# A change to a kernel

A Trainium2 kernel in raw Bass. Each change is traced through the code before it is run; then its result is given, and at the end why.

## The inputs

From the reference program:

~~~python
D_MODEL = 1024
BATCH = 1
SEQ = 1024
DEPTH = 2
CHUNK = 64
EXPAND = 2
D_INNER = EXPAND * D_MODEL
POOL_WINDOWS = (2, 4, 8, 16)
N_POOL_GROUPS = len(POOL_WINDOWS)
POOL_GROUP = D_INNER // N_POOL_GROUPS
HGRN_HEAD_DIM = 128
HGRN_HEADS = D_INNER // HGRN_HEAD_DIM
N_MIXERS = 2
N_POOL_LAYERS = (DEPTH + 1) // 2
N_HGRN_LAYERS = DEPTH // 2
EPS = 1e-6
DEPTH_2 = 1
N_MEM = 256
HEAD_DIM = 64
ATT_HEADS = 4
ATT_WIDTH = ATT_HEADS * HEAD_DIM
CONV_WIDTH = 384
CONV_KERNEL = 31
CONV_PAD = CONV_KERNEL // 2
RWKV_HEADS = 6
RWKV_WIDTH = RWKV_HEADS * HEAD_DIM
MIX_WIDTH = ATT_WIDTH + CONV_WIDTH + RWKV_WIDTH
DECAY_RANK = 64
ICLR_RANK = 64
GATE_RANK = 128
RWKV_PROJ = 3 * RWKV_WIDTH + 2 * DECAY_RANK + 2 * ICLR_RANK + GATE_RANK
IN_PROJ = ATT_WIDTH + 2 * CONV_WIDTH + RWKV_PROJ
N_EXPERTS = 16
EXPERT_FF = 1024
CAPACITY_FACTOR = 2
NORM_EPS = 1e-6
LN_EPS = 1e-5
GN_EPS = 64e-5
L2_EPS = 1e-12
DECAY_SCALE = 0.606531
_drawn_inputs = setup_inputs
def setup_inputs(seed=0):
    out = dict(first_inputs(seed))
    for name, value in second_inputs(seed + 1).items():
        if name != "x":
            out[name + "_2"] = value
    return out
def setup_inputs(seed=0):
    import zlib
    import numpy as np
    out = dict(_drawn_inputs(seed))
    spreads = {}
    factors = {'norm_mem_g_2': 8.0,
     'conv_b_2': 25.248,
     'conv_ln_b_2': 49.704,
     'k_k_2': 48.552,
     'lnx_g_2': 12.958,
     'lnx_b_2': 61.888,
     'conv_ln_g_2': 8.0,
     'k_a_2': 2.964,
     'norm_ffn_g_2': 6.822}
    for name, (base, spread) in spreads.items():
        noise = np.random.default_rng([zlib.crc32(name.encode()), seed]).standard_normal(out[name].shape)
        drawn = base * np.exp(spread * noise) if base else spread * noise
        out[name] = __import__('jax').numpy.asarray(drawn.astype(out[name].dtype))
    for name, factor in factors.items():
        out[name] = (out[name] * factor).astype(out[name].dtype)
    return out
~~~

## The kernel

This version passes the check below. Parts that the changes do not touch are left out, as marked.

~~~python
import concourse.bass as bass
from concourse import mybir
import numpy as np
F32 = mybir.dt.float32
U8 = mybir.dt.uint8
U32 = mybir.dt.uint32
ALU = mybir.AluOpType
ACT = mybir.ActivationFunctionType
P = 128
T = 1024
D = 1024
TT = T // P
# ... lines 13 to 16 left out
GT = DI // G // P
WINDOWS = (2, 4, 8, 16)
PADL = 16
HEADS = DI // P
EPS = 1e-6
HALVES = (64, 32, 16, 8, 4)
MEM = 256
AH = 4
CT = 3
# ... lines 26 to 31 left out
JOINS = (2, 4, 8, 16, 32, 64)
# ... lines 33 to 35 left out
for _name, _n in (("norm0", KD), ("norm1", KD), ("pool_scale", KI), ("lb0", KI), ("lb1", KI),
                  ("hgrn_g", KI), ("norm_mix", KD), ("norm_mem", KD),
                  ("conv_w", CT * CONV_K), ("conv_b", CT), ("conv_g", CT), ("conv_beta", CT),
                  ("mu_prev", RT), ("mu_next", RT), ("w0", 2 * CT), ("a0", 2 * CT), ("k_k", CT),
                  ("k_a", CT), ("r_k", CT), ("lnx_g", CT), ("lnx_b", CT), ("router", KD * NE)):
    PAR[_name] = (_at, _n)
    _at += _n
PAR_N = _at
CON = {}
_at = 0
for _name, _n in (("ident", P), ("ones", P), ("inv_count", PADL), ("blocks64", P)):
    CON[_name] = (_at, _n)
    _at += _n
# ... lines 49 to 55 stand in the diff
def constants():
    c = np.zeros((P, CON_N), np.float32)
    a, n = CON["ident"]
    c[:, a:a + n] = np.eye(P)
# ... lines 60 to 67 left out
def rwkv_masks():
    c = np.zeros((P, RWM_N), np.float32)
    r, q = np.arange(P)[:, None], np.arange(P)[None, :]
    a, n = RWM["rw_mask"]
    for d, before in enumerate((r < q, r > q)):
        upto = before | (r == q)
        c[:, a + 640 * d:a + 640 * (d + 1)] = np.concatenate(
# ... lines 75 to 82 stand in the diff
    return c
def level_masks():
    s = np.arange(P)[:, None]
    parts = []
    for h in HALVES:
        t = np.array([t for t in range(P) if t % (2 * h) >= h])[None, :]
# ... lines 89 to 93 left out
    return np.concatenate([np.tile(m, (1, 4)) for m in parts] + keep, 1).astype(np.float32)
class Memory:
    def __init__(self, nc):
# ... lines 97 to 100 left out
        self.par = sb("sb_par", [P, PAR_N], F32)
# ... lines 102 to 105 left out
        self.zt = sb("sb_zt", [P, KI, T], F32)
# ... lines 107 to 111 left out
        self.ps = nc.alloc_psum_tensor("ps", [P, 4, 1024], F32)
# ... lines 113 to 124 left out
    def c(self, name):
        a, n = CON[name]
        return self.con[:, a:a + n]
class Weights:
    def __init__(self, nc):
        self.loaded = [nc.alloc_semaphore(f"weights_loaded_{s}") for s in range(2)]
# ... lines 131 to 144 left out
def norm_transpose(nc, M, W, tag, gain, load=None, store=None, prefetch=()):
    sem = M.semaphore
# ... lines 147 to 156 left out
    with nc.Block() as block:
# ... lines 158 to 170 left out
        def _(act):
# ... lines 172 to 179 left out
            nc.scalar.activation(M.small[:, 8:8 + TT], M.small[:, 0:TT], ACT.Sqrt,
                                 scale=1.0 / D, bias=M.eps).then_inc(root, 1)
# ... lines 182 to 207 left out
def pool_layer(nc, M, W, n0, w_in, w_grp, prefetch=()):
    sem = M.semaphore
    grp_in = sem("pool_group_weights")
    zeroed = sem("pool_pads_zeroed")
    v_mm, v_cp = sem("pool_values_summed"), sem("pool_values_copied")
# ... lines 213 to 216 left out
    LW = PADL + T
# ... lines 218 to 221 left out
    V = scratch(GT * LW).rearrange("p (a n) -> p a n", a=GT)
    S = [scratch(2 * LW).rearrange("p (a n) -> p a n", a=2) for _ in range(2)]
# ... lines 224 to 226 left out
    scale = M.p("pool_scale")
    steps = [0]
    with nc.Block() as block:
# ... lines 230 to 241 left out
        def _(pe):
            unit = 0
            def free(u):
                if u < 4:
                    return
                u -= 4
                g, r = divmod(u, 3 * GT)
                pe.wait_ge((v_cp, g_cp, m_cp)[r // GT], g * GT + r % GT + 1)
# ... lines 250 to 335 left out
def out_projection(nc, M, W, tag, n0, zt, kt, w_out, residual, prefetch=()):
    sem = M.semaphore
# ... lines 338 to 340 left out
    chunks = D // cols
# ... lines 342 to 378 left out
def row_norm(nc, M, tag, gain_row, store, load=None, raw=None, prefetch=()):
    sem = M.semaphore
# ... lines 381 to 384 left out
    with nc.Block() as block:
# ... lines 386 to 402 left out
        def _(act):
# ... lines 404 to 411 left out
            nc.scalar.activation(M.small[:, 8:8 + TT], M.small[:, 0:TT], ACT.Sqrt,
                                 scale=1.0 / D, bias=M.eps).then_inc(root, 1)
# ... lines 414 to 426 left out
    M.eps = M.small[:, 63:64]
# ... lines 428 to 443 left out
    sem = M.semaphore
# ... lines 445 to 447 left out
    M.lb, M.oml = M.bounds[:, 0:KI], M.bounds[:, KI:2 * KI]
# ... lines 449 to 473 left out
def hgrn_gates(nc, M, W, n0, w_gate, prefetch=()):
# ... lines 475 to 502 left out
    for half in range(2):
# ... lines 504 to 508 left out
def hgrn_heads(nc, M, W, n0, w_heads, prefetch=()):
    assert n0 % 2 == 0
    sem = M.semaphore
# ... lines 512 to 518 left out
    LOG = scratch(T)
    QRY = scratch(T)
    CUM = scratch(T)
    VAL = [tiles(scratch(T)) for _ in range(2)]
    LEV = [scratch(T) for _ in HALVES]
    DQ, DK = scratch(T), scratch(T)
    QE, KE = scratch(T), scratch(T)
    KET = scratch(T)
    SC = scratch(T)
    ST = tiles(scratch(T))
# ... lines 529 to 533 left out
    cleared, begun, picked = sem("hgrn_cleared"), sem("scores_copy_begun"), sem("scores_picked")
    f_mm, q_mm, v_mm = sem("forget_summed"), sem("query_summed"), sem("value_summed")
    f_cp, q_cp, v_cp = sem("forget_copied"), sem("query_copied"), sem("value_copied")
    exped, plus1, recip = sem("forget_exp"), sem("forget_plus_one"), sem("forget_sigmoid")
    key, gate, log, cum = sem("key_ready"), sem("forget_gate"), sem("forget_log"), sem("decay_summed")
    offs, decayed = sem("level_offsets"), sem("level_decays")
    lev, ke = sem("levels_ready"), sem("edge_keys_ready")
    t_mm, t_cp = sem("edge_keys_turned"), sem("edge_keys_copied")
    s_mm, s_cp = sem("scores_summed"), sem("scores_copied")
    kv_mm, st = sem("tile_states_summed"), sem("states_ready")
    o_mm, o_cp, sq = sem("output_summed"), sem("output_copied"), sem("output_squared")
    n_mm, n_cp, rs = sem("square_sum"), sem("norm_log"), sem("norm_ready")
    z1, z = sem("output_scaled"), sem("head_done")
    U0, U1, U2, U3 = (M.ps[:, u, :] for u in range(4))
    def blocks(ap, h):
        return ap.rearrange("p (n two h) -> p n two h", two=2, h=h)
    def head(i, c):
        return i * 2 + c
    def loop(eng, body, first=None, last=None):
# ... lines 553 to 559 left out
    with nc.Block() as block:
        @block.sync
        def _(sp):
# ... lines 563 to 565 left out
            with sp.Fori(1, HEADS // 2) as i:
                for c in range(2):
                    sp.wait_ge(W.used, i * 2 + (n0 + c - 1))
                    sp.dma_start(M.ring[:, c, 0:3 * KD * P], w_heads[i * 2 + c]).then_inc(W.loaded[c], 16)
# ... lines 570 to 572 left out
        def _(pe):
            def weights(i, c):
                pe.wait_ge(W.loaded[c % 2], i * 16 + 16 * ((n0 + c) // 2 + 1))
                return M.ring[:, c % 2, 0:3 * KD * P].rearrange("p (k n) -> p k n", k=KD)
            def project_forget(i, c, w):
                feature_tile(nc, M, 0, w, slice(P, 2 * P)).then_inc(f_mm, 1)
            def project_rest(i, c, w):
                feature_tile(nc, M, 2, w, slice(0, P)).then_inc(q_mm, 1)
# ... lines 581 to 585 left out
                pe.wait_ge(v_mm, head(i, c) + 1)
                pe.sem_inc(W.used, 1)
            def square_sum(i, c):
                pe.wait_ge(sq, head(i, c) + 1)
                for half in range(2):
# ... lines 591 to 629 stand in the diff
                if not last_head:
# ... lines 631 to 658 stand in the diff
            project_forget(0, 0, w)
            project_rest(0, 0, w)
            loop(pe, body)
            pe.wait_ge(st, HEADS * 7)
            square_sum(HEADS // 2 - 1, 1)
        @block.scalar
        def _(act):
            act_ = nc.scalar.activation
            def forget_exp(h1):
                act.wait_ge(f_cp, h1)
                act_(KEY, KEY, ACT.Exp).then_inc(exped, 1)
            def forget_log(h1):
                act.wait_ge(gate, h1)
                act_(LOG, LOG, ACT.Ln).then_inc(log, 1)
            def copies(h1, slot, first=False):
# ... lines 674 to 676 left out
                act_(QRY, U2, ACT.Copy).then_inc(q_cp, 1)
                act.wait_ge(v_mm, h1)
                act_(VAL[slot], U3.rearrange("p (a n) -> p a n", a=TT), ACT.Copy).then_inc(v_cp, 1)
# ... lines 680 to 722 left out
        def _(dve):
            tt = nc.vector.tensor_tensor
            def forget(h1, col, before=None, first=False):
# ... lines 726 to 728 left out
                nc.vector.tensor_scalar(KEY, U0, -1.0, 40.0, ALU.mult, ALU.min).then_inc(f_cp, 1)
# ... lines 730 to 733 left out
                nc.vector.tensor_scalar(LOG, KEY, 1.0, None, ALU.add).then_inc(plus1, 1)
                dve.wait_ge(plus1, h1)
                nc.vector.reciprocal(LOG, LOG).then_inc(recip, 1)
                dve.wait_ge(recip, h1)
                nc.vector.scalar_tensor_tensor(KEY, KEY, oml, LOG, ALU.mult, ALU.mult).then_inc(key, 1)
                nc.vector.tensor_scalar(LOG, LOG, oml, lb, ALU.mult, ALU.add).then_inc(gate, 1)
                dve.wait_ge(log, h1)
                nc.vector.tensor_tensor_scan(CUM, keep, LOG, 0.0, ALU.mult, ALU.add).then_inc(cum, 1)
# ... lines 742 to 748 stand in the diff
                    tt(x[:, :, 0, :], ref, b[:, :, 0, :], ALU.subtract)
                    tt(x[:, :, 1, :], b[:, :, 1, :], ref, ALU.subtract).then_inc(offs, 1)
                b = CUM.rearrange("p (n f) -> p n f", f=4)
                tt(DQ.rearrange("p (n f) -> p n f", f=4), b, b[:, :, 1:2].to_broadcast([P, T // 4, 4]),
# ... lines 753 to 756 left out
                tt(tiles(KE), b[:, :, P - 1:P].to_broadcast([P, TT, P]), b, ALU.subtract).then_inc(offs, 1)
                dve.wait_ge(q_cp, h1)
                dve.wait_ge(key, h1)
                for n, h in enumerate(HALVES):
                    dve.wait_ge(decayed, (h1 - 1) * 10 + n + 1)
                    x = blocks(LEV[n], h)
                    tt(x[:, :, 0, :], x[:, :, 0, :], blocks(KEY, h)[:, :, 0, :], ALU.mult)
                    tt(x[:, :, 1, :], x[:, :, 1, :], blocks(QRY, h)[:, :, 1, :], ALU.mult)
                dve.wait_ge(decayed, (h1 - 1) * 10 + 8)
                tt(DK, DK, KEY, ALU.mult)
                tt(DQ, DQ, QRY, ALU.mult)
# ... lines 768 to 801 stand in the diff
                        dve.wait_ge(st, (h1 - 1) * 7 + t)
# ... lines 803 to 809 stand in the diff
                nc.vector.scalar_tensor_tensor(LOG, LOG, gain[:, bass.ds(h, 1)], KET, ALU.mult,
                                               ALU.mult).then_inc(z1, 1)
                dve.wait_ge(z1, h1)
                zt = M.zt[:, bass.ds(h, 1), :]
                tt(zt, zt, LOG.unsqueeze(1), ALU.mult).then_inc(z, 1)
# ... lines 815 to 824 left out
            nc.vector.memset(SC, 0.0).then_inc(cleared, 1)
            dve.wait_ge(cleared, 1)
# ... lines 827 to 832 left out
        self.ap, self.at = ap, 0
# ... lines 834 to 840 left out
        self.eng, self.sem, self.n = eng, sem, 0
# ... lines 842 to 851 left out
    M.pf = z(RT * T, RT)
    M.conv = z(CT * T, CT)
    M.qt = c(2 * T, 2)
    M.u = c(CT * (T + 2 * CPAD + 2), CT)
    M.kt = c(2 * MEM, 2)
    M.vm = c(2 * MEM, 2)
    M.mix_free = c.at
def memory_keys(nc, M, W, n0, mem, w_kv, prefetch=()):
    sem = M.semaphore
# ... lines 861 to 924 left out
def mixer_projections(nc, M, W, n0, w_in, prefetch=()):
    sem = M.semaphore
# ... lines 927 to 1013 left out
    sem = M.semaphore
    s_mm, mx, ng, ex, rc, pr = (sem(f"att_{x}") for x in ("scores", "max", "bias", "exp", "recip", "probs"))
    p_mm, p_cp, o_mm, o_cp = (sem(f"att_{x}") for x in ("probs_turned", "probs_copied", "out_summed", "out_copied"))
# ... lines 1017 to 1019 left out
    scale = 64.0 ** -0.5
# ... lines 1021 to 1026 left out
            def scores(t):
                if t >= 2:
                    pe.wait_ge(ex, AH * (t - 1))
                for at, a in enumerate(ORDER):
                    o = 64 * (a % 2)
                    last = nc.tensor.matmul(M.ps[:, t % 2, at * MEM:(at + 1) * MEM],
                                            lhsT=M.qt[o:o + 64, a // 2, t * P:(t + 1) * P],
                                            rhs=M.kt[o:o + 64, a // 2, :], start=True, stop=True)
                last.then_inc(s_mm, 1)
# ... lines 1036 to 1103 left out
    sem = M.semaphore
# ... lines 1105 to 1111 left out
        for half in range(2):
# ... lines 1113 to 1144 left out
def rwkv_common(nc, M, small_w, vt_dram, g_dram, prefetch=(), W=None):
    sem = M.semaphore
# ... lines 1147 to 1150 left out
    M.rw_w = z(9 * P, 3)
    M.kk = c(CT * T, CT)
    M.ks = c(CT * T, CT)
    M.rw_tiles = [c(T) for _ in range(12)] + [z(T) for _ in range(2)]
    sq = c.ap[:, 6 * T:9 * T].rearrange("p (a n) -> p a n", a=CT)
    vt = c.ap[:, 9 * T:12 * T].rearrange("p (a c n) -> p a c n", a=CT, n=P)
# ... lines 1157 to 1223 left out
    sem = M.semaphore
# ... lines 1225 to 1349 left out
                sp.dma_start(bonus_dram[p], M.ks[:, p, :]).then_inc(out, 16)
            sp.wait_ge(out, 16 * (24 + CT))
# ... lines 1352 to 1358 stand in the diff
        sem(f"rs_{x}") for x in ("turned", "turned_copied", "rhs_summed", "rhs_copied", "u_summed", "u_copied"))
    y_mm, y_cp, s_mm, s_ad, s_cp = (sem(f"rs_{x}") for x in ("y_summed", "y_added", "state_summed", "state_added",
                                                           "state_ready"))
# ... lines 1362 to 1379 stand in the diff
        return MASKS[:, a:a + n]
    rwm, pair = mask("rw_mask"), mask("pair_mask")
    F = M.ps[:, :, :].rearrange("p a n -> p (a n)")
# ... lines 1383 to 1390 stand in the diff
        body(0, 1, False)
        with eng.Fori(1, TT // 2) as i:
            body(i, 0, False)
            body(i, 1, False)
    with nc.Block() as block:
        @block.sync
        def _(sp):
            sp.dma_start(MASKS, masks_dram).then_inc(m_in, 16)
            def load(i, c):
                s = i * 2 + c
                chunks = (s, -s + (TT - 1))
# ... lines 1402 to 1421 stand in the diff
                        if not first:
                            if g == 0:
# ... lines 1424 to 1430 stand in the diff
                        k, b, a = (inp[o:o + 64, d, p, w, :] for w in (0, 2, 3))
                        kr = inp[o:o + 64, d, p, 0:2, :].rearrange("p w n -> p (w n)")
                        nc.tensor.matmul(F[:, base + 256 * p:base + 256 * (p + 1)], lhsT=b, rhs=kr,
# ... lines 1434 to 1440 left out
                for n, b in enumerate(JOINS):
                    for g, (d, par) in enumerate(groups):
                        if n == 0:
                            pe.wait_ge(init, s * 4 + (g + 1))
                        else:
# ... lines 1446 to 1515 stand in the diff
            def body(i, c, first):
                s = i * 2 + c
                act.wait_ge(t_mm, s + 1)
                if not first:
# ... lines 1520 to 1529 stand in the diff
            def body(i, c, first):
                s = i * 2 + c
                for g, (d, par) in enumerate(groups):
# ... lines 1533 to 1536 left out
                    nc.gpsimd.tensor_tensor(X[g], src[0], b3(pair[:, 0:P]), ALU.mult).then_inc(initp, 1)
                    nc.gpsimd.tensor_tensor(Z[g], src[1], b3(pair[:, P:2 * P]), ALU.mult).then_inc(initp, 1)
                    pool.wait_ge(initp, s * 12 + (3 * g + 2))
                    nc.gpsimd.tensor_tensor(X[g], X[g], b3(M.c("ident")), ALU.add).then_inc(initp, 1)
                    nc.gpsimd.tensor_tensor(Z[g], Z[g], b3(M.c("ident")), ALU.add).then_inc(init, 1)
                    pool.wait_ge(initp, s * 12 + (3 * g + 3))
            pool.wait_ge(m_in, 16)
            run(pool, body)
        @block.vector
        def _(dve):
            tt = nc.vector.tensor_tensor
            def body(i, c, first):
                s = i * 2 + c
                sm, new = SM[c], SM[1 - c]
                for g, (d, par) in enumerate(groups):
                    base = 2048 * par
                    dve.wait_ge(a_mm, s * 4 + (g + 1))
                    if not first:
                        dve.wait_ge(y_mm, s)
                        dve.wait_ge(init, s * 4)
                    m = 640 * d
                    tt(BM[g], F[:, base:base + 768].rearrange("p (a n) -> p a n", a=CT), b3(rwm[:, m:m + 256]), ALU.mult)
                    tt(KM[g], F[:, base + 768:base + 1536].rearrange("p (a n) -> p a n", a=CT),
                       b3(rwm[:, m + 256:m + 512]), ALU.mult)
                    tt(LL[g], F[:, base + 1536:base + 1920].rearrange("p (a n) -> p a n", a=CT),
                       b3(rwm[:, m + 512:m + 640]), ALU.mult).then_inc(a_cp, 1)
# ... lines 1563 to 1585 stand in the diff
                    dve.wait_ge(y_mm, s)
# ... lines 1587 to 1596 stand in the diff
                    last = tt(y, y, F[:, 2048 + 512 * d:2048 + 512 * d + 384].rearrange("p (a n) -> p a n", a=CT),
# ... lines 1598 to 1609 stand in the diff
    sem = M.semaphore
    ins, m_mm, cen, sqd, v_mm, root, step, fin = (
# ... lines 1612 to 1614 left out
    Y = M.ht[:, 5:8, :]
    eps = M.small[:, 60:61]
    def head_sum(unit, x):
        for half in range(2):
# ... lines 1619 to 1660 left out
class ExpertMemory:
    def __init__(self, nc, M):
# ... lines 1663 to 1665 left out
        self.loaded = {k: [nc.alloc_semaphore(f"expert_{k}_loaded_{j}") for j in range(2)] for k in self.w}
# ... lines 1667 to 1670 left out
def route(nc, M, E):
    sem = M.semaphore
    t_mm, t_cp, l_mm, mx, ce, ex, step, a_mm, pick, i_mm = (
# ... lines 1674 to 1684 left out
    with nc.Block() as block:
# ... lines 1686 to 1716 left out
        def _(dve):
# ... lines 1718 to 1728 left out
            for r in range(CAP // 8):
                src, dst = rows[r % 2], rows[1 - r % 2]
# ... lines 1731 to 1739 left out
def experts(nc, M, E, w, hf_dram, acc_dram):
    sem = M.semaphore
# ... lines 1742 to 1746 left out
    def half(kind, j):
# ... lines 1748 to 1870 left out
    M, W = Memory(nc), Weights(nc)
    h1, x2, hf, acc = (scratch(n, [T, D]) for n in ("h1_rows", "x2_rows", "ffn_rows", "acc_rows"))
    rw, vt = scratch("rwkv_operands", [2, TT, P, CT * 4 * P]), scratch("rwkv_values", [TT, P, CT * P])
# ... lines 1874 to 1883 left out
    chunks = [c for s in stages for c in s]
# ... lines 1885 to 1889 left out
    M.sent = {0, 1}
    pool_layer(nc, M, W, starts[0], A["pool_in"], A["pool_grp"], prefetch=ahead(starts[1]))
    M.stage_end()
    M.sent = {starts[1], starts[1] + 1}
    out_projection(nc, M, W, "pool_out", starts[1], M.zt, KI, A["pool_out"], A["x"], prefetch=ahead(starts[2]))
    M.stage_end()
    M.sent = {starts[2], starts[2] + 1}
# ... lines 1897 to 1900 left out
    M.sent = {starts[3], starts[3] + 1}
    hgrn_heads(nc, M, W, starts[3], A["hgrn_heads"], prefetch=ahead(starts[4]))
    M.stage_end()
    M.sent = {starts[4], starts[4] + 1}
    out_projection(nc, M, W, "hgrn_out", starts[4], M.zt, KI, A["hgrn_out"], h1, prefetch=ahead(starts[5]))
    M.stage_end()
    M.sent = {starts[5], starts[5] + 1}
# ... lines 1908 to 1914 left out
    M.sent = {starts[6], starts[6] + 1}
    mixer_projections(nc, M, W, starts[6], A["mix_in"], prefetch=ahead(starts[7]))
    M.stage_end()
    M.sent = {starts[7], starts[7] + 1}
# ... lines 1919 to 1949 left out
    par = np.zeros((P, PAR_N), f32)
# ... lines 1951 to 1961 left out
        at, n = PAR[name]
        par[:, at:at + n] = by_feature(v)
    at, n = PAR["conv_w"]
    par[:, at:at + n] = second["conv_w"][0].reshape(CONV_K, CT, P).transpose(2, 1, 0).reshape(P, n)
    at, n = PAR["router"]
# ... lines 1967 to 2002 left out
~~~

## The check

Each version is built for the chip and then run in the instruction-level simulator with its race detector on. The run must end, and the outputs must be finite and agree with the reference within bounds. A version can fail by a data race, a semaphore race, a deadlock, NaN or inf, wrong values, a read of memory that it has not written, or a refusal by the build. The simulator fills memory that was never written with NaN and refuses most reads of bytes that still belong to an earlier tile.

## Change 1, to the kernel above

~~~diff
--- before.py
+++ after.py
@@ -49,7 +49,7 @@
 CON_N = _at
 RWM = {}
 _at = 0
-for _name, _n in (("rw_mask", 2 * 640), ("join_mask", 6 * 64), ("pair_mask", 2 * P)):
+for _name, _n in (("rw_mask", 2 * 640), ("join_mask", 6 * P), ("pair_mask", 2 * P)):
     RWM[_name] = (_at, _n)
     _at += _n
 RWM_N = _at
@@ -75,8 +75,7 @@
             [-1.0 * before, 1.0 * upto, 1.0 * before, 1.0 * upto, -1.0 * before.T], 1)
     a, n = RWM["join_mask"]
     for n, b in enumerate(JOINS):
-        first = np.array([j for j in range(P) if j % (2 * b) < b])[None, :]
-        c[:, a + 64 * n:a + 64 * (n + 1)] = (r // (2 * b) == first // (2 * b)) & (r % (2 * b) >= b)
+        c[:, a + P * n:a + P * (n + 1)] = (r // (2 * b) == q // (2 * b)) & (r % (2 * b) >= b) & (q % (2 * b) < b)
     a, n = RWM["pair_mask"]
     c[:, a:a + P] = (r // 2 == q // 2) & (r > q)
     c[:, a + P:a + 2 * P] = (r // 2 == q // 2) & (r < q)
@@ -591,39 +590,30 @@
                     last = nc.tensor.matmul(M.ps[:, 1, half * 512:(half + 1) * 512], lhsT=ones,
                                             rhs=KET[:, half * 512:(half + 1) * 512], start=True, stop=True)
                 last.then_inc(n_mm, 1)
-            def scores(i, c, g):
-                a, b = (1, 2) if g == 0 else (3, 0)
-                for j in range(4):
-                    t = 4 * g + j
-                    nc.tensor.matmul(M.ps[:, a, j * P:(j + 1) * P], lhsT=DK[:, t * P:(t + 1) * P],
-                                     rhs=DQ[:, t * P:(t + 1) * P], start=True, stop=True)
-                for n, h in enumerate(HALVES):
-                    if n == 2:
-                        last.then_inc(s_mm, 1)
-                        if g == 0:
-                            pe.wait_ge(q_cp, head(i, c) + (2 if (c < 1 or not M.last_head) else 1))
-                        else:
-                            pe.wait_ge(t_cp, head(i, c) + 1)
-                    unit, at = (a, 512 + 256 * n) if n < 2 else (b, 256 * (n - 2))
+            def scores(i, c, g, free):
+                pairs = [(DK, DQ)] + [(x, x) for x in LEV]
+                for n, (key, query) in enumerate(pairs):
+                    unit = (3 * g + n // 2 + 1) % 4
+                    if n % 2 == 0:
+                        free(n // 2)
                     for j in range(4):
                         t = 4 * g + j
-                        last = nc.tensor.matmul(
-                            M.ps[:, unit, at + 64 * j:at + 64 * (j + 1)], lhsT=LEV[n][:, t * P:(t + 1) * P],
-                            rhs=blocks(LEV[n][:, t * P:(t + 1) * P], h)[:, :, 1, :], start=True, stop=True)
-                last.then_inc(s_mm, 1)
+                        at = 512 * (n % 2) + j * P
+                        last = nc.tensor.matmul(M.ps[:, unit, at:at + P], lhsT=key[:, t * P:(t + 1) * P],
+                                                rhs=query[:, t * P:(t + 1) * P], start=True, stop=True)
+                    if n % 2:
+                        last.then_inc(s_mm, 1)
             def body(i, c, first, last_head=False):
                 h = head(i, c)
-                M.last_head = last_head
                 if not last_head:
                     ni, ncc = (i, c + 1) if c == 0 else (i + 1, 0)
                     w = weights(ni, ncc)
-                    pe.wait_ge(*((f_cp, 1) if first else (s_cp, h * 4)))
+                    pe.wait_ge(*((f_cp, 1) if first else (s_cp, h * 6)))
                     project_forget(ni, ncc, w)
                 if not first:
                     pi, pc = (i, 0) if c == 1 else (i - 1, 1)
+                    square_sum(pi, pc)
                     pe.wait_ge(st, h * 7)
-                    square_sum(pi, pc)
-                    pe.wait_ge(o_cp, h)
                 else:
                     pe.wait_ge(q_cp, 1)
                     pe.wait_ge(v_cp, 1)
@@ -631,28 +621,38 @@
                     project_rest(ni, ncc, w)
                     pe.wait_ge(f_cp, h + 2)
                 elif not first:
-                    pe.wait_ge(s_cp, h * 4)
+                    pe.wait_ge(s_cp, h * 6)
                 pe.wait_ge(ke, h + 1)
                 for t in range(TT):
                     last = nc.tensor.transpose(M.ps[:, 0, t * P:(t + 1) * P], KE[:, t * P:(t + 1) * P], ident)
                 last.then_inc(t_mm, 1)
-                if not first:
-                    pe.wait_ge(n_cp, h)
-                scores(i, c, 0)
-                pe.wait_ge(v_cp, h + (1 if last_head else 2))
-                scores(i, c, 1)
-                pe.wait_ge(s_cp, h * 4 + 1)
+                ahead = 1 if last_head else 2
+                def free_first(n):
+                    if n == 0 and not first:
+                        pe.wait_ge(n_cp, h)
+                    elif n == 1:
+                        pe.wait_ge(q_cp, h + ahead)
+                    elif n == 2:
+                        pe.wait_ge(v_cp, h + ahead)
+                def free_second(n):
+                    if n == 0:
+                        pe.wait_ge(t_cp, h + 1)
+                    else:
+                        pe.wait_ge(s_cp, h * 6 + n)
+                scores(i, c, 0, free_first)
+                scores(i, c, 1, free_second)
+                pe.wait_ge(s_cp, h * 6 + 3)
                 for t in range(TT - 1):
-                    last = nc.tensor.matmul(M.ps[:, 1, t * P:(t + 1) * P], lhsT=KET[:, t * P:(t + 1) * P],
+                    last = nc.tensor.matmul(M.ps[:, 3, t * P:(t + 1) * P], lhsT=KET[:, t * P:(t + 1) * P],
                                             rhs=VAL[c][:, t, :], start=True, stop=True)
                 last.then_inc(kv_mm, 1)
-                pe.wait_ge(s_cp, h * 4 + 4)
+                pe.wait_ge(s_cp, h * 6 + 6)
                 pe.wait_ge(st, h * 7 + 7)
                 for t in range(TT):
-                    nc.tensor.matmul(M.ps[:, 2, t * P:(t + 1) * P], lhsT=VAL[c][:, t, :],
+                    nc.tensor.matmul(M.ps[:, 1, t * P:(t + 1) * P], lhsT=VAL[c][:, t, :],
                                      rhs=SC[:, t * P:(t + 1) * P], start=True, stop=t == 0)
                     if t:
-                        last = nc.tensor.matmul(M.ps[:, 2, t * P:(t + 1) * P], lhsT=ST[:, t, :],
+                        last = nc.tensor.matmul(M.ps[:, 1, t * P:(t + 1) * P], lhsT=ST[:, t, :],
                                                 rhs=QE[:, t * P:(t + 1) * P], start=False, stop=True)
                 last.then_inc(o_mm, 1)
             w = weights(0, 0)
@@ -742,7 +742,7 @@
             def levels(h1, first=False):
                 dve.wait_ge(cum, h1)
                 if not first:
-                    dve.wait_ge(s_mm, (h1 - 1) * 4)
+                    dve.wait_ge(s_mm, (h1 - 1) * 6)
                 for n, h in enumerate(HALVES):
                     b, x = blocks(CUM, h), blocks(LEV[n], h)
                     ref = b[:, :, 0, h - 1:h].to_broadcast([P, T // (2 * h), h])
@@ -768,34 +768,36 @@
                 tt(QE, QE, QRY, ALU.mult).then_inc(lev, 1)
                 dve.wait_ge(decayed, (h1 - 1) * 10 + 10)
                 tt(KE, KE, KEY, ALU.mult).then_inc(ke, 1)
-            def pick(g, at, h, data):
+            def pick(g, h, data):
                 out = SC[:, 512 * g:512 * (g + 1)]
                 if h:
                     n = HALVES.index(h)
                     mask = M.hmask[:, 256 * n:256 * (n + 1)]
                     out = blocks(out, h)[:, :, 1, :]
-                    data = data[:, at:at + 256].rearrange("p (n h) -> p n h", h=h)
+                    data = blocks(data, h)[:, :, 1, :]
                     mask = mask.rearrange("p (n h) -> p n h", h=h)
                 else:
                     mask = M.hmask[:, 1280:1792]
-                    data = data[:, 0:512]
                 return nc.vector.copy_predicated(out, mask, data)
             def attend(h1, first=False):
                 if not first:
                     dve.wait_ge(o_mm, h1 - 1)
-                for g, (a, b) in enumerate(((U1, U2), (U3, U0))):
-                    for n, (unit, at, h) in enumerate(((a, 0, 0), (a, 512, 64), (a, 768, 32),
-                                                       (b, 0, 16), (b, 256, 8), (b, 512, 4))):
-                        if n % 3 == 0:
-                            dve.wait_ge(s_mm, (h1 - 1) * 4 + 2 * g + n // 3 + 1)
-                        if n or g:
-                            dve.wait_ge(picked if n % 3 else s_cp,
-                                        (h1 - 1) * (8 if n % 3 else 4) + (4 * g + n - n // 3 if n % 3 else 2 * g + n // 3))
+                for k in range(6):
+                    unit = M.ps[:, (k + 1) % 4, :]
+                    for j in range(2):
+                        if j == 0:
+                            dve.wait_ge(s_mm, (h1 - 1) * 6 + k + 1)
+                        if j:
+                            dve.wait_ge(picked, (h1 - 1) * 6 + k + 1)
+                        elif k:
+                            dve.wait_ge(s_cp, (h1 - 1) * 6 + k)
                         dve.sem_inc(begun, 1)
-                        pick(g, at, h, unit).then_inc(s_cp if n % 3 == 2 else picked, 1)
+                        level = (0,) + HALVES
+                        pick(k // 3, level[2 * (k % 3) + j], unit[:, 512 * j:512 * (j + 1)]
+                             ).then_inc(s_cp if j else picked, 1)
                 dve.wait_ge(kv_mm, h1)
                 for t in range(TT - 1):
-                    kv = U1[:, t * P:(t + 1) * P]
+                    kv = U3[:, t * P:(t + 1) * P]
                     if t == 0:
                         nc.vector.tensor_copy(ST[:, 1, :], kv).then_inc(st, 1)
                     else:
@@ -803,7 +805,7 @@
                         nc.vector.scalar_tensor_tensor(ST[:, t + 1, :], ST[:, t, :], END[:, t:t + 1], kv,
                                                        ALU.mult, ALU.add).then_inc(st, 1)
                 dve.wait_ge(o_mm, h1)
-                nc.vector.tensor_copy(LOG, U2).then_inc(o_cp, 1)
+                nc.vector.tensor_copy(LOG, U1).then_inc(o_cp, 1)
             def finish(h, h1):
                 dve.wait_ge(rs, h1)
                 dve.wait_ge(o_cp, h1)
@@ -1352,7 +1354,7 @@
 def rwkv_steps(nc, M, rw_dram, vt_dram, masks_dram):
     sem = M.semaphore
     loaded = [sem(f"rs_loaded_{c}") for c in range(2)]
-    m_in, zero = sem("rs_masks_in"), sem("rs_zeroed")
+    m_in, zero, cleared = sem("rs_masks_in"), sem("rs_zeroed"), sem("rs_values_cleared")
     a_mm, a_cp, init, initp = sem("rs_triangles"), sem("rs_triangles_masked"), sem("rs_inverse_begun"), sem("rs_pairs")
     p_mm, p_cp, x_mm, x_cp = (sem(f"rs_{x}") for x in ("half_summed", "half_masked", "join_summed", "joined"))
     t_mm, t_cp, r_mm, r_cp, u_mm, u_cp = (
@@ -1362,18 +1364,18 @@
     c = Cut(zt_flat(M))
     e = Cut(M.scr[:, :])
     IN = [c(2 * 3 * 4 * P).rearrange("p (d a w n) -> p d a w n", d=2, a=3, w=4) for _ in range(2)]
-    V = [c(2 * CT * P, 2) for _ in range(2)]
+    V = [c(2 * CT * 2 * P).rearrange("p (d a e n) -> p d a e n", d=2, a=CT, e=2) for _ in range(2)]
     KM = [c(CT * 256, CT) for _ in range(4)]
     LL = [c(CT * P, CT) for _ in range(4)]
     X = [c(CT * P, CT) for _ in range(4)]
     BM = [e(CT * 256, CT) for _ in range(4)]
     Z = [e(CT * P, CT) for _ in range(4)]
-    P1 = [[e(CT * P, CT) for _ in range(2)] for _ in JOINS]
-    R0 = [e(2 * CT * 64).rearrange("p (d a n) -> p d a n", d=2, a=CT) for _ in range(2)]
+    P1 = [e(CT * P, CT) for _ in range(4)]
+    R0 = e(2 * CT * 2 * P).rearrange("p (d a e n) -> p d a e n", d=2, a=CT, e=2)
     U = e(2 * CT * P, 2)
     TOK = e(12 * P, 12)
     MASKS = e(RWM_N)
-    SM = [c(6 * 64, 6) for _ in range(2)]
+    SM = [e(6 * P, 6) for _ in range(2)]
     Y = M.ht[:, 5:8, :]
     def mask(name):
         a, n = RWM[name]
@@ -1383,8 +1385,6 @@
     L = len(JOINS)
     def b3(ap):
         return ap.unsqueeze(1).to_broadcast([P, CT, ap.shape[1]])
-    def halves(ap, b):
-        return ap.rearrange("p a (n two h) -> p a n two h", two=2, h=b)
     groups = [(g // 2, g % 2) for g in range(4)]
     def run(eng, body):
         body(0, 0, True)
@@ -1402,20 +1402,23 @@
                 for d in range(2):
                     src = rw_dram[d, bass.ds(chunks[d], 1), :, :].rearrange("o p n -> (o p) n")
                     sp.dma_start(IN[c][:, d].rearrange("p a w n -> p (a w n)"), src).then_inc(loaded[c], 16)
-                    sp.dma_start(V[c][:, d, :], vt_dram[bass.ds(chunks[d], 1), :, :].rearrange("o p n -> (o p) n")
-                                 ).then_inc(loaded[c], 16)
+                    vt = vt_dram[bass.ds(chunks[d], 1), :, :].rearrange("o p (a e n) -> (o p) a e n", e=2, n=64)
+                    for par in range(2):
+                        sp.dma_start(V[c][:, d, :, par, 64 * par:64 * par + 64], vt[:, :, par, :]
+                                     ).then_inc(loaded[c], 16)
+            sp.wait_ge(cleared, 2)
             load(0, 0)
             load(0, 1)
             with sp.Fori(1, TT // 2) as i:
                 for c in range(2):
-                    sp.wait_ge(y_mm, i * 2 + (c - 1))
+                    sp.wait_ge(s_mm, i * 2 + (c - 1))
                     load(i, c)
         @block.tensor
         def _(pe):
             def body(i, c, first):
                 s = i * 2 + c
                 inp, v, sm = IN[c], V[c], SM[c]
-                pe.wait_ge(loaded[c], i * 64 + 64)
+                pe.wait_ge(loaded[c], i * 96 + 96)
                 for g, (d, par) in enumerate(groups):
                     o, base = 64 * par, 2048 * par
                     if g < 2:
@@ -1424,7 +1427,7 @@
                                 pe.wait_ge(t_cp, s)
                             else:
                                 pe.wait_ge(y_cp, s)
-                                pe.wait_ge(s_ad, s)
+                                pe.wait_ge(s_ad, s * 2)
                     else:
                         pe.wait_ge(a_cp, s * 4 + (g - 1))
                     for p in range(CT):
@@ -1446,70 +1449,69 @@
                             pe.wait_ge(x_cp, s * (4 * L) + (4 * (n - 1) + g + 1))
                         low = LL[g] if d else BM[g]
                         for p in range(CT):
-                            at = 512 * g + 64 * p
-                            last = nc.tensor.matmul(F[:, at:at + 64], lhsT=low[:, p, 0:P],
-                                                    rhs=halves(X[g], b)[:, p, :, 0, :], start=True, stop=True)
+                            at = 512 * g + P * p
+                            last = nc.tensor.matmul(F[:, at:at + P], lhsT=low[:, p, 0:P], rhs=X[g][:, p, :],
+                                                    start=True, stop=True)
                         last.then_inc(p_mm, 1)
                     for g, (d, par) in enumerate(groups):
                         pe.wait_ge(p_cp, s * (4 * L) + (4 * n + g + 1))
-                        p1 = P1[n][g % 2]
                         for p in range(CT):
-                            at = 2048 + 512 * g + 64 * p
+                            at = 512 * g + P * p
                             if n < L - 1 or d == 1:
-                                last = nc.tensor.matmul(F[:, at:at + 64], lhsT=Z[g][:, p, :],
-                                                        rhs=halves(p1, b)[:, p, :, 0, :], start=True, stop=True)
+                                last = nc.tensor.matmul(F[:, 2048 + at:2048 + at + P], lhsT=Z[g][:, p, :],
+                                                        rhs=P1[g][:, p, :], start=True, stop=True)
                             if n < L - 1 or d == 0:
-                                last = nc.tensor.matmul(F[:, at + 192:at + 256], lhsT=p1[:, p, :],
-                                                        rhs=halves(Z[g], b)[:, p, :, 1, :], start=True, stop=True)
+                                last = nc.tensor.matmul(F[:, at:at + P], lhsT=P1[g][:, p, :], rhs=Z[g][:, p, :],
+                                                        start=True, stop=True)
                         last.then_inc(x_mm, 1)
+                pe.wait_ge(x_cp, s * (4 * L) + 4 * L)
                 for w in range(2):
                     for dp in range(6):
                         at = (6 * w + dp) * P
                         last = nc.tensor.transpose(F[:, at:at + P], inp[:, dp // 3, dp % 3, 2 + w, :], M.c("ident"))
                 last.then_inc(t_mm, 1)
-                pe.wait_ge(x_cp, s * (4 * L) + 4 * L)
-                pe.wait_ge(zero, 1)
+                pe.wait_ge(zero, 4)
                 if not first:
-                    pe.wait_ge(s_cp, s)
-                for g, (d, par) in enumerate(groups):
-                    o = 64 * par
-                    for p in range(CT):
-                        at = 2048 + 512 * par + 192 * d + 64 * p
-                        nc.tensor.matmul(F[:, at:at + 64], lhsT=inp[o:o + 64, d, p, 0, :], rhs=sm[o:o + 64, 3 * d + p, :],
-                                         start=True, stop=False)
-                        h = 64 * (2 * p + par)
-                        last = nc.tensor.matmul(F[:, at:at + 64], lhsT=KM[g][:, p, 0:P], rhs=v[:, d, h:h + 64],
-                                                start=False, stop=True)
+                    pe.wait_ge(s_cp, s * 2)
+                pairs = [(d, p) for d in range(2) for p in range(CT)]
+                for d, p in pairs:
+                    r = F[:, 2048 + 512 * d + P * p:2048 + 512 * d + P * (p + 1)]
+                    nc.tensor.matmul(r, lhsT=inp[:, d, p, 0, :], rhs=sm[:, 3 * d + p, :], start=True, stop=False)
+                    for par in range(2):
+                        last = nc.tensor.matmul(r, lhsT=KM[2 * d + par][:, p, 0:P], rhs=v[:, d, p, par, :],
+                                                start=False, stop=par == 1)
                 last.then_inc(r_mm, 1)
                 pe.wait_ge(r_cp, s * 2 + 2)
-                for g, (d, par) in enumerate(groups):
-                    inv_t = X[g] if d else Z[g]
-                    for p in range(CT):
-                        at = 3072 + 512 * d + 64 * (2 * p + par)
-                        last = nc.tensor.matmul(F[:, at:at + 64], lhsT=inv_t[:, p, :], rhs=R0[par][:, d, p, :],
-                                                start=True, stop=True)
+                for d, p in pairs:
+                    inv_t = X if d else Z
+                    u = F[:, 3072 + 512 * d + P * p:3072 + 512 * d + P * (p + 1)]
+                    for par in range(2):
+                        last = nc.tensor.matmul(u, lhsT=inv_t[2 * d + par][:, p, :], rhs=R0[:, d, p, par, :],
+                                                start=par == 0, stop=par == 1)
                 last.then_inc(u_mm, 1)
-                pe.wait_ge(t_cp, s + 1)
-                pe.wait_ge(u_cp, s + 1)
-                for g, (d, par) in enumerate(groups):
-                    o = 64 * par
-                    for p in range(CT):
-                        at, h = 3072 + 64 * (3 * d + p), 64 * (2 * p + par)
-                        nc.tensor.matmul(F[o:o + 64, at:at + 64], lhsT=TOK[:, 3 * d + p, o:o + 64],
-                                         rhs=U[:, d, h:h + 64], start=True, stop=False)
-                        last = nc.tensor.matmul(F[o:o + 64, at:at + 64], lhsT=TOK[:, 6 + 3 * d + p, o:o + 64],
-                                                rhs=v[:, d, h:h + 64], start=False, stop=True)
+                for d, p in pairs:
+                    y = F[:, 2048 + 512 * d + P * p:2048 + 512 * d + P * (p + 1)]
+                    nc.tensor.matmul(y, lhsT=sm[:, 3 * d + p, :], rhs=inp[:, d, p, 1, :], start=True, stop=False)
+                    for par in range(2):
+                        if (d, p, par) == (0, 0, 0):
+                            pe.wait_ge(t_cp, s + 1)
+                            pe.wait_ge(u_cp, s + 1)
+                        o, h = 64 * par, 64 * (2 * p + par)
+                        nc.tensor.matmul(y[o:o + 64, :], lhsT=U[:, d, h:h + 64],
+                                         rhs=BM[2 * d + par][:, p, P:2 * P], start=False, stop=False,
+                                         skip_group_check=True)
+                    for par in range(2):
+                        last = nc.tensor.matmul(y, lhsT=v[:, d, p, par, :], rhs=KM[2 * d + par][:, p, P:2 * P],
+                                                start=False, stop=par == 1)
+                last.then_inc(y_mm, 1)
+                for d, p in pairs:
+                    ds = F[:, 3072 + 512 * d + P * p:3072 + 512 * d + P * (p + 1)]
+                    nc.tensor.matmul(ds, lhsT=TOK[:, 3 * d + p, :], rhs=U[:, d, P * p:P * (p + 1)],
+                                     start=True, stop=False)
+                    for par in range(2):
+                        last = nc.tensor.matmul(ds, lhsT=TOK[:, 6 + 3 * d + p, :], rhs=v[:, d, p, par, :],
+                                                start=False, stop=par == 1)
                 last.then_inc(s_mm, 1)
-                for g, (d, par) in enumerate(groups):
-                    o = 64 * par
-                    for p in range(CT):
-                        at, h = 2048 + 512 * d + P * p, 64 * (2 * p + par)
-                        y = F[o:o + 64, at:at + P]
-                        nc.tensor.matmul(y, lhsT=U[:, d, h:h + 64], rhs=BM[g][:, p, P:2 * P], start=True, stop=False)
-                        nc.tensor.matmul(y, lhsT=v[:, d, h:h + 64], rhs=KM[g][:, p, P:2 * P], start=False, stop=False)
-                        last = nc.tensor.matmul(y, lhsT=sm[o:o + 64, 3 * d + p, :], rhs=inp[o:o + 64, d, p, 1, :],
-                                                start=False, stop=True)
-                last.then_inc(y_mm, 1)
             run(pe, body)
         @block.scalar
         def _(act):
@@ -1520,10 +1522,14 @@
                     act.wait_ge(s_mm, s)
                 nc.scalar.activation(TOK.rearrange("p a n -> p (a n)"), F[:, 0:12 * P], ACT.Copy).then_inc(t_cp, 1)
                 act.wait_ge(r_mm, s + 1)
+                if first:
+                    act.wait_ge(zero, 4)
                 for par in range(2):
-                    at = 2048 + 512 * par
-                    nc.scalar.activation(R0[par].rearrange("p d a n -> p (d a n)"), F[:, at:at + 384], ACT.Copy,
-                                         scale=-1.0).then_inc(r_cp, 1)
+                    for d in range(2):
+                        src = F[:, 2048 + 512 * d:2048 + 512 * d + 384].rearrange("p (a e n) -> p a e n", a=CT, e=2)
+                        last = nc.scalar.activation(R0[:, d, :, par, 64 * par:64 * par + 64], src[:, :, par, :],
+                                                    ACT.Copy, scale=-1.0)
+                    last.then_inc(r_cp, 1)
             run(act, body)
         @block.gpsimd
         def _(pool):
@@ -1563,23 +1569,16 @@
                 for n, b in enumerate(JOINS):
                     for g, (d, par) in enumerate(groups):
                         dve.wait_ge(p_mm, s * (4 * L) + (4 * n + g + 1))
-                        if g >= 2:
-                            dve.wait_ge(x_mm, s * (4 * L) + (4 * n + g - 1))
-                        src = F[:, 512 * g:512 * g + 192].rearrange("p (a n h) -> p a n h", a=CT, h=b)
-                        m = mask("join_mask")[:, 64 * n:64 * (n + 1)].rearrange("p (n h) -> p n h", h=b)
-                        m = m.unsqueeze(1).to_broadcast([P, CT, 64 // b, b])
-                        tt(halves(P1[n][g % 2], b)[:, :, :, 0, :], src, m, ALU.mult).then_inc(p_cp, 1)
+                        m = mask("join_mask")[:, P * n:P * (n + 1)]
+                        tt(P1[g], F[:, 512 * g:512 * g + 384].rearrange("p (a n) -> p a n", a=CT), b3(m),
+                           ALU.mult).then_inc(p_cp, 1)
                     for g, (d, par) in enumerate(groups):
                         dve.wait_ge(x_mm, s * (4 * L) + (4 * n + g + 1))
-                        for k, (dst, half) in enumerate(((X[g], 0), (Z[g], 1))):
+                        for k, dst in enumerate((X[g], Z[g])):
                             if n == L - 1 and k == d:
                                 continue
-                            if n == L - 1 and k != 1 - d:
-                                continue
-                            at = 2048 + 512 * g + 192 * k
-                            src = F[:, at:at + 192].rearrange("p (a n h) -> p a n h", a=CT, h=b)
-                            part = halves(dst, b)[:, :, :, half, :]
-                            last = tt(part, part, src, ALU.add)
+                            at = 2048 * (1 - k) + 512 * g
+                            last = tt(dst, dst, F[:, at:at + 384].rearrange("p (a n) -> p a n", a=CT), ALU.add)
                         last.then_inc(x_cp, 1)
                 dve.wait_ge(u_mm, s + 1)
                 if not first:
@@ -1587,10 +1586,18 @@
                 nc.vector.tensor_copy(U, F[:, 3072:4096].rearrange("p (d n) -> p d n", d=2)[:, :, 0:384]
                                       ).then_inc(u_cp, 1)
                 dve.wait_ge(s_mm, s + 1)
-                tt(new, sm, F[:, 3072:3072 + 384].rearrange("p (a n) -> p a n", a=6), ALU.add).then_inc(s_ad, 1)
-                dve.wait_ge(s_ad, s + 1)
                 car = M.carry[:, bass.ds(s, 1), :].rearrange("p o n -> p (o n)")
-                tt(new, new, car.unsqueeze(2).to_broadcast([P, 6, 64]), ALU.mult).then_inc(s_cp, 1)
+                for o in (0, 64):
+                    r, q = slice(o, o + 64), slice(o, o + 64)
+                    for d in range(2):
+                        ds = F[r, 3072 + 512 * d:3072 + 512 * d + 384].rearrange("p (a n) -> p a n", a=CT)
+                        last = tt(new[r, 3 * d:3 * d + 3, q], sm[r, 3 * d:3 * d + 3, q], ds[:, :, q], ALU.add)
+                    last.then_inc(s_ad, 1)
+                for j, o in enumerate((0, 64)):
+                    r, q = slice(o, o + 64), slice(o, o + 64)
+                    dve.wait_ge(s_ad, s * 2 + (j + 1))
+                    tt(new[r, :, q], new[r, :, q], car[r].unsqueeze(2).to_broadcast([64, 6, 64]),
+                       ALU.mult).then_inc(s_cp, 1)
                 dve.wait_ge(y_mm, s + 1)
                 for d, ch in enumerate((s, -s + (TT - 1))):
                     y = Y[:, :, bass.ds(ch * P, P)]
@@ -1598,12 +1605,11 @@
                               ALU.add)
                 last.then_inc(y_cp, 1)
                 dve.wait_ge(y_cp, s + 1)
-            nc.vector.memset(SM[0], 0.0).then_inc(zero, 1)
-            nc.vector.memset(Y, 0.0).then_inc(zero, 1)
-            for n in range(L):
-                for g in range(2):
-                    nc.vector.memset(P1[n][g], 0.0).then_inc(zero, 1)
-            dve.wait_ge(zero, 2 + 2 * L)
+            for v in V:
+                nc.vector.memset(v, 0.0).then_inc(cleared, 1)
+            for place in (SM[0], SM[1], Y, R0):
+                nc.vector.memset(place, 0.0).then_inc(zero, 1)
+            dve.wait_ge(zero, 4)
             dve.wait_ge(m_in, 16)
             run(dve, body)
 def rwkv_finish(nc, M, bonus_dram, g_dram):
~~~

### Trace

1. Hunks in order.
- `RWM["join_mask"]` grows from 6*64 to 6*P columns, and its fill uses full-width masks.
- HGRN PE: `scores` becomes six 512-column bank products per group pair, units `(3*g+n//2+1)%4`, with six `s_mm` per head. KV sums move to unit 3 and output to unit 1. `square_sum` precedes the `st` wait, and the `o_cp` wait goes.
- HGRN DVE: `levels`, `pick`, `attend` and the unit names change.
- `rwkv_steps` buffers: V padded to [2,3,2,128], P1 four tiles, R0 padded, SM 6*P and moved to `e`, new `cleared`.
- SP: three DMAs per direction, waiting on `s_mm`.
- PE: full-width joins, later transposes, block-diagonal state, y before state.
- ACT: four R0 copies.
- DVE: full joins, `s_ad` and `s_cp` twice per step, new memsets.

2. HGRN units. PE, g=0: n=0,1→unit 1, n=2,3→2, n=4,5→3. For g=1: 0, 1, 2. DVE reads `M.ps[:, (k+1) % 4, :]`, k=0..5: 1,2,3,0,1,2. The levels `(0,)+HALVES` match `[(DK,DQ)]+LEV` in order. Each product fills one 2 KiB bank, and each matmul is its own start/stop group.

3. Are units free when PE refills them (head h)? Unit 1: `n_cp >= h`, so the norm sum was read. Unit 2: `q_cp >= h+2`; unit 3: `v_cp >= h+2`; unit 0 in group 1: `t_cp >= h+1`. Unit 1 again: `s_cp >= 6h+1`, where k=0 is done; unit 2 again: 6h+2. KV into unit 3 waits 6h+3, after pick k=2. Output into unit 1 waits 6h+6 and `st` 7h+7. All are covered.

4. Does losing `pe.wait_ge(o_cp, h)` expose anything? The output sat in unit 2, which `project_rest` overwrites; now it sits in unit 1. The next writer of unit 1 is `square_sum`, behind `sq >= h`, and the square is of LOG, the tile which `tensor_copy(LOG, U1)` fills. The ACT lines for the square are left out. `project_rest` writes units 2 and 3: unit 2's last pick is under `s_cp >= 6h`, unit 3's KV reads under `st >= 7h`. The writer of unit 0 waits 6h too.

5. Semaphore totals. `picked` gets 6 per head and its wait is 6(h1-1)+k+1: at k=0 of head 1 that is 1, at k=5 it is 6. `s_cp` waits are 6(h1-1)+k for k≥1. `begun` remains 12 per head, as 2*6 before. `levels` waits `s_mm` 6 per head.
Could a left-out ACT wait on `begun` now cycle? PE needs `v_cp` before the third `s_mm`, so `begun` can reach only 4 rather than 6 before the value copy. The lines are left out, so this remains a small open risk.

6. `pick` shapes: `blocks(data,h)[:, :, 1, :]` is 512/(2h) × h = 256 elements, equal to mask and output. For h=0 all are 512. The DVE instruction has one PSUM tensor input.

7. RWKV space. `c`: 6144+3072+3072+1536+1536 = 15360 of KI*T = 16384 words. `e`: before 14208; after 3072+1536+1536+1536+768+1536+2304+1536 = 13824. It shrinks.

8. Join algebra. PE forms `low.T @ X` in bank g; DVE masks it to lower-left blocks. `Z.T @ P1` goes to bank 4+g and DVE adds it to X at `2048*(1-0)+512g`; `P1.T @ Z` goes to bank g and is added to Z at 512g. Last level: d=0 computes only Z, and DVE skips k=0; d=1 computes only X, and DVE skips k=1. Agreement holds.
Bank g is overwritten after `p_cp` for that g; level n+1 waits `x_cp` 24s+4(n-1)+g+1 in its own numbering. P1 is written in full before PE reads it, so its lost memset matters nothing. Rewriting P1[g] follows a later `p_mm`, and matmuls complete in order.

9. Transposes fill banks 0 to 2, where Z sums now live. The moved `pe.wait_ge(x_cp, ... + 4*L)` precedes them. The r sums in banks 4 and 5 and u sums in 6 and 7 lie behind it too.

10. Loads: 2 directions × 3 DMAs × 16 = 96 per slot fill; `i * 96 + 96` matches. For i=1, c=0 SP waits `s_mm >= 1`, the finish of step 0, last user of slot 0; for i=3, c=1 it waits 6, after step 5. V's padding: memset→`cleared` 2→SP→DMA→`loaded`→PE. Source [P,3,64] equals the destination slice shape. The 5-dimensional memsets have four free dims, matching four step/count pairs.

11. Accumulation. r: state product starts, two padded-V products add. Starting the next p clears the bank's bits, but only finished groups lose them; data stays, as the Trainium skill's PSUM page states. y: the full-height state product sets all four quadrants, then U products add on `y[o:o+64, :]`, then padded V covers 128 rows. The half-height products thus land on set bits. `skip_group_check=True` names a builder option whose acceptance no printed line shows.

12. Block-diagonal correctness: both SM slots get `memset`, and DVE only writes `[r, :, q]` with equal 64-ranges, so cross-head blocks remain zero. R0 padding is zeroed; ACT waits `zero >= 4` on its first step, PE likewise before r. u with `inv_t[2d+par]` and padded R0 places each head in its own 64 columns. The state update's off-diagonal blocks are computed but never read.

13. WAR hazards with the new y/state order. BM and KM: DVE waits `y_mm >= s`, after r and y. U: DVE's own previous `s_mm` wait covers the state product, now last. TOK: ACT waits `s_mm >= s`. `new` is last read by PE in step s-1, before `s_mm`. R0: the next `r_mm` follows the old u products. PSUM banks 4-7 on the next step: `y_cp >= s`, `s_ad >= 2s`. u banks are refilled after `u_cp`.

14. DVE state counts: step 0 `s_ad` waits 1, 2; step 3 waits 7, 8; step 7 waits 15, 16. `s_cp` reaches 2s for PE. The multiply's two SBUF inputs start on the same partition, 0 or 64. The next step reads `sm` after `y_cp`, carried by a later DVE op than the multiply.

15. Is there a cycle? y waits `t_cp` and `u_cp`; ACT produces `t_cp` before waiting `r_mm`, and DVE produces `u_cp` after `u_mm`. None depends on y of the same step.

16. Weighing: no certain fault appears. The riskiest new access is the half-partition accumulation into y, closed by the full `start=True` state product before it and by `pe.wait_ge(u_cp, s + 1)`. Second is the unit rotation, closed by `free_first` and `free_second`. A possible unseen ACT use of `begun` and the option name keep some doubt. The forecast is a pass.

Verdict before the run: it passes the check (chance of passing: 83 in 100).

### Result

The version passed the check.

## Why change 1 passed

A near version failed with a data race:

~~~text
RaceCondition: Single-core race (core 0)
WRITE(sb_zt) without proper synchronization with prior op READ(sb_zt) which is PE instruction #5848, but this WRITE is only synchronized with PE instructions through #5846. The current op is SDMA packets on HWDGE queue of SP (qSPDynamicHW) engines 0,1,2,3,4,5,6,7,8,9,10,11,12,13,14,15 (#142 on engine 0).
Prior Instruction I-8086 :  PE Matmult out=[dt.float32@ps_set+3072:[[4096, 128], [1, 128]]] in=[dt.float32@sb_zt_set+6144:[[16384, 128], [1, 128]], dt.float32@sb_scr_set+9216:[[18432, 128], [1, 128]]] start_tensor_calc=False stop_tensor_calc=False tile_size=(128, 128) tile_position=(0, 0) 
[cut]
~~~

From that version to this one:

~~~diff
--- before.py
+++ after.py
@@ -1412,5 +1412,5 @@
             with sp.Fori(1, TT // 2) as i:
                 for c in range(2):
-                    sp.wait_ge(y_mm, i * 2 + (c - 1))
+                    sp.wait_ge(s_mm, i * 2 + (c - 1))
                     load(i, c)
         @block.tensor
~~~

The easiest place to break was the reuse of the `V` and `IN` slots. The old PE body ended with the y products, so `y_mm` was the step's last use of `V[c]`. The change puts y first, and the state products after `y_mm` still read `rhs=v[:, d, p, par, :]`. The kernel is kept right by `sp.wait_ge(s_mm, i * 2 + (c - 1))`: for i=1, c=0 it needs `s_mm` 1, which is step 0's last state product.

The near version waited on `y_mm` there, and its message names the pair. The matmul writes ps+3072 and reads sb_zt+6144, which is `V[0]` (two `IN` slots of 3072), and sb_scr+9216, which is `TOK` at 8448 plus 6·128. That is the first `TOK[:, 6 + 3 * d + p, :]` product with d=p=par=0. It is PE #5848, two after #5846, the last one SP was ordered behind. The instruction between them is likely the `U` product.

The rule comes from the code and the message: a DMA refilling a slot must be ordered behind the slot's last reader, here by a wait on `s_mm`. The TensorE page adds that matmuls complete in program order, so `s_mm` also covers the earlier reads.

On a chip. No chip run of this version is shown, and a pass in the simulator leaves that open.

The trace in hindsight. The forecast was right. Step 10 decided it: it put the refill behind `s_mm >= 1`, "last user of slot 0", which is the line the near version lacks. It did not say that `y_mm` would now come too early; step 13 noted "the new y/state order" and the state product as "now last", but drew no conclusion from it for the SP refill.

Step 1 is false in "six 512-column bank products per group pair": there are six per group, `DK`/`DQ` and five levels, so twelve per head, with six `s_mm`.

The other totals recount: 15360 and 13824 words, 96 per slot fill, 12 `begun` per head.

Step 5's doubt about a possible left-out ACT wait on `begun`, and step 11's about `skip_group_check=True`, are settled for build and simulator. Step 4 also leaned on left-out ACT lines for the square.

To carry over. When a change reorders the products inside a step, find the new last reader of each double-buffered input and check that the refilling DMA's wait covers that product, with the count for the slot's previous step.
